# Up-projection phase: convolution drains placed ahead of the weight splits on the Scalar and Vector engines, a shorter split lead, and an earlier load of the sixth down-projection sum tile

A Trainium2 kernel in raw Bass, reviewed for correctness before it was run.

## The reference

~~~python
import jax, jax.numpy as jnp
from jax import lax
import numpy as np
D_MODEL = 1024
BATCH = 1
SEQ = 512
DEPTH = 1
GLA_HEADS = 4
GLA_QK = D_MODEL // 2
GLA_V = D_MODEL
GLA_DK = GLA_QK // GLA_HEADS
GLA_DV = GLA_V // GLA_HEADS
GLA_LOWRANK = 16
GLA_LOGIT_NORM = 16.0
HGRN_EXPAND = 128
HGRN_HEADS = D_MODEL // HGRN_EXPAND
HGRN_K = D_MODEL
HGRN_V = D_MODEL
HGRN_DV = HGRN_V // HGRN_HEADS
D_FF = ((8 * D_MODEL // 3 + 255) // 256) * 256
CONV_W = 3
CHUNK = 64
EPS = 1e-6
IN_SIZES = (GLA_QK, GLA_QK, GLA_V, GLA_V, GLA_LOWRANK,
            HGRN_K, HGRN_K, HGRN_V, HGRN_V, D_MODEL, D_MODEL)
D_IN = sum(IN_SIZES)
kernel_name = "hybrid_gla_hgrn2_convffn_adaln"
def rmsnorm(x, w):
    x32 = x.astype(jnp.float32)
    return x32 * lax.rsqrt(jnp.mean(x32 * x32, axis=-1, keepdims=True) + EPS) * w.astype(jnp.float32)
def chunk_gated_linear_attn(q, k, v, log_g, scale):
    B, T, H, dk = q.shape
    dv = v.shape[-1]
    N = T // CHUNK
    def blk(t):
        return t.astype(jnp.float32).reshape(B, N, CHUNK, H, t.shape[-1]).transpose(0, 3, 1, 2, 4)
    q, k, v, log_g = blk(q) * scale, blk(k), blk(v), blk(log_g)
    b = jnp.cumsum(log_g, axis=3)
    b_ref = b[..., CHUNK // 2 - 1:CHUNK // 2, :]
    b_last = b[..., -1:, :]
    causal = jnp.tril(jnp.ones((CHUNK, CHUNK), dtype=bool))
    scores = jnp.einsum('bhnik,bhnjk->bhnij', q * jnp.exp(b - b_ref), k * jnp.exp(b_ref - b))
    scores = jnp.where(causal, scores, 0.0)
    o_intra = jnp.einsum('bhnij,bhnjv->bhniv', scores, v)
    chunk_state = jnp.einsum('bhnjk,bhnjv->bhnkv', k * jnp.exp(b_last - b), v)
    chunk_decay = jnp.exp(b_last[..., 0, :])
    def step(S, inp):
        d, u = inp
        return d[..., None] * S + u, S
    _, S_prev = lax.scan(step, jnp.zeros((B, H, dk, dv), jnp.float32),
                         (jnp.moveaxis(chunk_decay, 2, 0), jnp.moveaxis(chunk_state, 2, 0)))
    S_prev = jnp.moveaxis(S_prev, 0, 2)
    o_inter = jnp.einsum('bhnik,bhnkv->bhniv', q * jnp.exp(b), S_prev)
    return (o_intra + o_inter).transpose(0, 2, 3, 1, 4).reshape(B, T, H, dv)
def token_mixer(h, w_in, w_gk2, b_gk2, gla_norm_w, lb, hgrn_norm_w, w_out):
    B, T, _ = h.shape
    proj = h @ w_in
    idx = np.cumsum(np.array(IN_SIZES))[:-1].tolist()
    gq, gk, gv, gg, glr, hq, hf, hi, hg, ma, mb = jnp.split(proj, idx, axis=-1)
    def heads(t, n):
        return t.reshape(B, T, n, t.shape[-1] // n)
    log_alpha = jax.nn.log_sigmoid((glr @ w_gk2 + b_gk2).astype(jnp.float32)) / GLA_LOGIT_NORM
    o_a = chunk_gated_linear_attn(heads(gq, GLA_HEADS), heads(gk, GLA_HEADS), heads(gv, GLA_HEADS),
                                  heads(log_alpha, GLA_HEADS), GLA_DK ** -0.5)
    y_a = (rmsnorm(o_a, gla_norm_w) * jax.nn.silu(heads(gg, GLA_HEADS))).reshape(B, T, GLA_V)
    sf = jax.nn.sigmoid(hf.astype(jnp.float32))
    f = lb + (1.0 - lb) * sf
    key = (1.0 - lb) * jax.nn.sigmoid(-hf.astype(jnp.float32))
    o_b = chunk_gated_linear_attn(heads(jax.nn.silu(hq), HGRN_HEADS), heads(key, HGRN_HEADS),
                                  heads(hi, HGRN_HEADS), heads(jnp.log(f), HGRN_HEADS), HGRN_EXPAND ** -0.5)
    y_b = (rmsnorm(o_b, hgrn_norm_w) * jax.nn.silu(heads(hg, HGRN_HEADS))).reshape(B, T, HGRN_V)
    merged = jax.nn.sigmoid(ma) * y_a + jax.nn.sigmoid(mb) * y_b
    return merged @ w_out
def conv_ffn(h, w_up, conv_w, conv_b, w_down):
    u = h @ w_up
    u = lax.conv_general_dilated(u, conv_w[:, None, :].astype(u.dtype), window_strides=(1,),
                                 padding=[(CONV_W - 1, 0)],
                                 dimension_numbers=('NWC', 'WIO', 'NWC'),
                                 feature_group_count=2 * D_FF) + conv_b
    gate, up = jnp.split(u, 2, axis=-1)
    return (jax.nn.silu(gate) * up) @ w_down
def setup_inputs(seed: int = 0) -> dict:
    key = jax.random.key(seed)
    ks = jax.random.split(key, 20)
    def nrm(k, shape, scale):
        return jax.random.normal(k, shape, jnp.float32) * scale
    return {
        "x": nrm(ks[0], (BATCH, SEQ, D_MODEL), 1.0),
        "c": nrm(ks[1], (BATCH, D_MODEL), 1.0),
        "w_ada": nrm(ks[2], (DEPTH, D_MODEL, 6 * D_MODEL), 0.5 * D_MODEL ** -0.5),
        "b_ada": nrm(ks[3], (DEPTH, 6 * D_MODEL), 0.02),
        "norm_mix_w": 1.0 + nrm(ks[4], (DEPTH, D_MODEL), 0.02),
        "w_in": nrm(ks[5], (DEPTH, D_MODEL, D_IN), D_MODEL ** -0.5),
        "w_gk2": nrm(ks[6], (DEPTH, GLA_LOWRANK, GLA_QK), GLA_LOWRANK ** -0.5),
        "b_gk2": nrm(ks[7], (DEPTH, GLA_QK), 0.1),
        "gla_norm_w": 1.0 + nrm(ks[8], (DEPTH, GLA_DV), 0.02),
        "hgrn_lb": nrm(ks[9], (DEPTH + 1, HGRN_K), 0.1),
        "hgrn_norm_w": 1.0 + nrm(ks[10], (DEPTH, HGRN_DV), 0.02),
        "w_out": nrm(ks[11], (DEPTH, D_MODEL, D_MODEL), D_MODEL ** -0.5),
        "norm_ffn_w": 1.0 + nrm(ks[12], (DEPTH, D_MODEL), 0.02),
        "w_up": nrm(ks[13], (DEPTH, D_MODEL, 2 * D_FF), D_MODEL ** -0.5),
        "conv_w": nrm(ks[14], (DEPTH, CONV_W, 2 * D_FF), CONV_W ** -0.5),
        "conv_b": nrm(ks[15], (DEPTH, 2 * D_FF), 0.02),
        "w_down": nrm(ks[16], (DEPTH, D_FF, D_MODEL), D_FF ** -0.5),
        "final_norm_w": 1.0 + nrm(ks[17], (D_MODEL,), 0.02),
    }
def reference(x, c, w_ada, b_ada, norm_mix_w, w_in, w_gk2, b_gk2, gla_norm_w, hgrn_lb,
              hgrn_norm_w, w_out, norm_ffn_w, w_up, conv_w, conv_b, w_down, final_norm_w):
    out_dtype = x.dtype
    lb_all = jnp.cumsum(jax.nn.softmax(hgrn_lb.astype(jnp.float32), axis=0), axis=0)
    c_act = jax.nn.silu(c.astype(jnp.float32))
    h_res = x
    for l in range(DEPTH):
        ada = c_act @ w_ada[l] + b_ada[l]
        sh_a, sc_a, g_a, sh_f, sc_f, g_f = [t[:, None, :] for t in jnp.split(ada, 6, axis=-1)]
        h = rmsnorm(h_res, norm_mix_w[l]) * (1.0 + sc_a) + sh_a
        h_res = h_res + g_a * token_mixer(h, w_in[l], w_gk2[l], b_gk2[l], gla_norm_w[l],
                                          lb_all[l], hgrn_norm_w[l], w_out[l])
        h = rmsnorm(h_res, norm_ffn_w[l]) * (1.0 + sc_f) + sh_f
        h_res = h_res + g_f * conv_ffn(h, w_up[l], conv_w[l], conv_b[l], w_down[l])
    return rmsnorm(h_res, final_norm_w).astype(out_dtype)
_drawn_inputs = setup_inputs
def setup_inputs(seed=0):
    import zlib
    import numpy as np
    out = dict(_drawn_inputs(seed))
    spreads = {}
    factors = {'b_ada': 2.736,
     'norm_mix_w': 8.0,
     'w_gk2': 2.728,
     'b_gk2': 8.0,
     'gla_norm_w': 27.145,
     'hgrn_lb': 8.0,
     'hgrn_norm_w': 22.985,
     'norm_ffn_w': 22.748,
     'conv_b': 21.99,
     'final_norm_w': 8.503}
    for name, (base, spread) in spreads.items():
        noise = np.random.default_rng([zlib.crc32(name.encode()), seed]).standard_normal(out[name].shape)
        drawn = base * np.exp(spread * noise) if base else spread * noise
        out[name] = __import__('jax').numpy.asarray(drawn.astype(out[name].dtype))
    for name, factor in factors.items():
        out[name] = (out[name] * factor).astype(out[name].dtype)
    return out
~~~

## The kernel before

This version passed the check below.

Parts that the change does not touch are left out, as marked.

~~~python
from contextlib import ExitStack
import concourse.bass as bass
from concourse import mybir
F32 = mybir.dt.float32
F32R = mybir.dt.float32r
BF16 = mybir.dt.bfloat16
U32 = mybir.dt.uint32
ALU = mybir.AluOpType
ACT = mybir.ActivationFunctionType
P = 128
D = 1024
T = 512
KT = D // P
TT = T // P
CHUNK = 64
NCH = T // CHUNK
GROUPS = 4
D_FF = 2816
FT = D_FF // P
GLA_QK, GLA_V, LOWRANK = 512, 1024, 16
GLA_DV = GLA_V // GROUPS
HGRN_DV = 128
LOGIT_NORM = 16.0
SCALE2 = 1.0 / 128
EPS = 1e-6
GQ, GK, GV, GG = 0, GLA_QK, 2 * GLA_QK, 2 * GLA_QK + GLA_V
GLR = GG + GLA_V
HQ = GLR + LOWRANK
HF, HI, HG, MA, MB = (HQ + i * D for i in range(1, 6))
VALUES = [(GV, 256), (GV + P, 256), (HI, 256), (HI + P, 256)]
REST = [(HF, 256), (HF + P, 256), (GG, 256), (GG + P, 256), (MA, 256), (MA + P, 256),
        (HQ, 256), (HQ + P, 256), (HG, 256), (HG + P, 256), (MB, 256), (MB + P, 256)]
UNITS = [(GQ, P), (GK, P)] + VALUES + REST
NU = len(UNITS)
S_A, S_HQ, S_B = 8, 12, 14
RING, RAW = 6, 3
PIECES = KT // 2
QUADS = [("A", 0), ("A", 1), ("A", 2), ("B", 0), ("B", 1), ("B", 2)]
PAIRS = len(QUADS) // 2
G11, GS1, GS2, GS4, GS3, G21, GA22 = range(7)
G_PASSES = ([(0, G11), (0, G21), (1, G11)] + [(0, p) for p in (GS1, GS2, GS4, GS3)] + [(1, G21), (0, GA22)]
            + [(1, p) for p in (GS1, GS2, GS4, GS3)] + [(2, G11), (1, GA22)]
            + [(2, p) for p in (GS1, GS2, GS4, GS3, G21, GA22)])
G_UNITS = [(q, p, i) for q, p in G_PASSES for i in range(2)]
NG = len(G_UNITS)
G_TILES = [(q, p, b) for q, p in G_PASSES if p in (GS4, GS3, G21, GA22) for b in range(2)]
NT = len(G_TILES)
G_STASHED = (G11, GS1, GS2)
G_SUM = 4
G_BLOCK = {G11: 0, GS1: 0, GS2: G_SUM, GA22: G_SUM, GS3: 1, GS4: 2, G21: 3}
G_PLACES = ((0, 2, 3, 1, 0), (4, 2, 3, 1, 0), (1, 2, 3, 0, 1))
G_FREED = {(1, 3): (0, G21), (1, 2): (0, GS4), (1, 1): (0, GS3), (2, 0): (1, G21), (2, 2): (1, GS4), (2, 1): (1, GS3),
           (2, 3): (1, GA22)}
G_X, G_Y, G_Z = ((6, 7), (4, 5), (6, 7)), (0, 1), (2, 3)
LEFT0 = 4
RUNS = ((0, 1, 6, 7, 12, 13), tuple(range(8)) + (12, 13), tuple(range(8)) + (12, 13), tuple(range(NU)))
EXEC = [(g, n) for g in range(GROUPS) for n in RUNS[g]]
SPLIT_AT = ({1: ((0, 6),), 6: ((0, 7), (1, 2)), 7: ((0, 12), (1, 3)), 12: ((0, 13), (1, 4)), 13: ((1, 0), (1, 1))},
# ... lines 59 to 64 left out
SPLITS = [(0, 0), (0, 1)] + [m for g in range(GROUPS) for n in RUNS[g] for m in SPLIT_AT[g].get(n, ())]
FIRST = PIECES + NG
U_OUT = FIRST + len(EXEC)
U_UP = U_OUT + KT
AHEAD_PAIRS, DUOS = 2, 8
TAIL_PAIRS = FT - AHEAD_PAIRS - 2 * DUOS
M1, M2, M3, M4, M5, M6, M7 = range(7)
DUO_SEQ = [(p, e) for d in range(DUOS) for p, e in ((M5, d), (M4, d - 1), (M1, d), (M3, d), (M6, d), (M2, d), (M7, d))
           if e >= 0] + [(M4, DUOS - 1)]
U_DUO = U_UP + 2 * AHEAD_PAIRS
U_TAIL = U_DUO + len(DUO_SEQ)
U_DOWN = U_TAIL + 2 * TAIL_PAIRS
LAST_DUO = DUOS - 1
H_HALF, T_HALF = KT // 2, T // 2
RING_ORDER = (M1, M3, M2)
assert U_OUT % RING == 0 and sorted(SPLITS[:-2]) == sorted(EXEC)
B_PROJ, B_MISC, B_STATE, B_O = 0, 2, 4, 6
V_BANKS = (0, 1, 4, 5)
OUT_BANKS = (0, 1, 4, 5)
LAST_BANKS = (5, 3)
SUM_BANK = 0
TAKE_AFTER = (1, 3)
MISC_Z = 2
MISC_T = (2, 2, 3)
MISC_S = (3, 3, 2)
O_B = (6, 7, 2, 3)
GROUP_STATES = 3 * (TT - 1)
CARRIED = (TT - 1) * P
EARLY, EARLIER = 3 * P, 2 * P
M_LO = (3, 3, 4, 4, 4, 4, 5, 6)
V_BADA, V_NMIX, V_NFFN, V_CONVB, V_LB, V_BGK = 0, 48, 56, 64, 108, 124
V_TAP0, V_TAP1, V_TAP2 = 128, 172, 256
SUMS_AFTER = {0: 1, 2: 2, 4: 3}
TURN_IN = {1: 1, 3: 2, 5: 3}
X_DVE = 2 * (TT - 1)
NP = FT // 2
COLS = D // 2
TOKS = T // 2
PASSES = ("11x11", "s1xt1", "s2xt2", "s4x22", "s3xt3", "12x21", "22xt4")
P11, PT1, PT2, P22, PT3, P21, PT4 = range(7)
WU = (NP + 1) // 2
DOWN = [(p, i) for p in (P11, PT1, PT2, P22, PT3, P21, PT4) for i in range(WU)]
ND = len(DOWN)
LAST = ND - 3
A_RANGES = ((0, 4), (4, 8), (8, NP))
A_RANGES_FIRST = ((2, 4), (4, 8), (8, NP))
A_SLOTS = 4
BANKS_X, BANKS_Y, BANKS_Z = (6, 7), (2, 3), (4, 5)
BANKS_OF = {P11: BANKS_X, PT1: BANKS_Y, PT2: BANKS_X, P22: BANKS_Y, PT3: BANKS_X, P21: BANKS_Z, PT4: BANKS_X}
OPENS = (P11, PT1, P21)
# ... lines 115 to 125 left out
A_UNITS = a_units()
A_AT = {(p, k): m for m, (p, q, k0, k1, j0, j1) in enumerate(A_UNITS) for k in range(k0, k1)}
A_OF = {(p, q): m for m, (p, q, k0, k1, j0, j1) in enumerate(A_UNITS)}
FOLDS = ((P11, 0, 0, True), (PT1, 1, 1, False), (PT2, 0, 1, False), (P22, 0, 1, False), (PT3, 1, 1, False),
         (P21, 0, 0, True))
FOLD_AT = {place(p, WU - 1) + RING: n for n, (p, i, half, plus) in enumerate(FOLDS)}
WEIGHED = [(0, 1), (1, 1), (2, 1), (3, 1), (0, 0), (1, 0), (2, 0), (3, 0)]
def slot(u):
    return u % RING
def raw_index(u):
    return u - FIRST - (len(DUO_SEQ) if u >= U_TAIL else 0)
def raw_slot(u):
    return raw_index(u) % RAW
def raw_count(u):
    return raw_index(u) // RAW + 1
def duo_at(p, d):
    return U_DUO + DUO_SEQ.index((p, d))
def duo_pair(d):
    return AHEAD_PAIRS + 2 * d
def gate_bank(d):
    return 4 * ((d + 1) % 2)
def up_bank(d):
    return gate_bank(d) + 2
def ring_unit(n):
    return duo_at(RING_ORDER[n % 3], n // 3)
def next_units(i):
    return (range(3, 4), range(4, 6), range(6, 8), range(8, 10))[i] if i < 4 else range(i + RING, i + RING + 1)
def last_of(parity, n):
    return n - 1 if (n - 1) % 2 == parity else n - 2
TAIL_BANKS = [gate_bank(DUOS + h) + b for h in range(2) for b in (2, 3, 0, 1)][:2 * TAIL_PAIRS]
TAIL_TILES = (4, 5, 2, 0, 3, 1, 4, 5)
def convs():
    out = []
    for d in range(-1, DUOS):
        f = duo_pair(d)
        for b, (bank, ch) in enumerate(((up_bank(d), FT + f), (up_bank(d) + 1, FT + f + 1),
                                        (gate_bank(d), f), (gate_bank(d) + 1, f + 1))):
            out.append((bank, ch, b, max(f - 1 + b % 2, 0)))
    for m, bank in enumerate(TAIL_BANKS):
# ... lines 165 to 168 left out
CONVS = convs()
UP_BANKS = (gate_bank(-1), up_bank(-1), gate_bank(-1) + 1, up_bank(-1) + 1)
CONV_TAIL = 2 * AHEAD_PAIRS + 4 * DUOS
assert len(CONVS) == 2 * FT
def conv_duo(d):
    return 2 * AHEAD_PAIRS + 4 * d
def convs_before(bank, n):
# ... lines 176 to 190 left out
def g_slot(j):
    return (j + 4) % RING
def bank_of(g, n):
    return B_PROJ + exec_of(g, n) % 2
# ... lines 195 to 220 left out
G_OUTS = (GS4, GS3, G21, GA22)
STASH_AT = {g_end(q, p) + RING + {(0, G11): 2, (1, G11): 6, (2, G11): 0}.get((q, p), -1): (q, p)
            for q, p in G_PASSES if p in G_STASHED}
FOLD_STEP = {g_end(q, p) + RING + {(0, G21): 2}.get((q, p), -(p == GS3)): (q, p) for q, p in G_PASSES if p in (GS4, GS3, G21)}
WEIGH_STEP = {g_end(q, p) + RING + {(0, G21): 4}.get((q, p), -(p == GS3)): (q, p) for q, p in G_PASSES if p in G_OUTS}
SIG_STEP = {j + 1: at for j, at in WEIGH_STEP.items()}
COMB_HI_STEP = {4: (0,), 6: (1,), 8: (2, 3)}
COMB_LO_STEP = {4: 0, 7: 1, 8: 2, 9: 3}
FIRST_SUM_STEP = {4: 0, 17: 1, 29: 2}
SUM_STEP = {2: (0, 1), 6: (2,), 8: (3,)}
assert len(STASH_AT) == 3 * PAIRS and len(FOLD_STEP) == 3 * PAIRS and len(WEIGH_STEP) == 4 * PAIRS
ADA_STEPS = {0: (7, 7), 1: (1, 2, 3, 3, 4, 4, 5, 6, 6), 2: (1, 2, 3, 3, 4, 4, 5, 6, 6),
             3: (1, 2, 3, 3, 4, 4, 5, 6, 8, 9, 10, 11)}
ADA_AT = [(g, n) for g in range(GROUPS) for n in ADA_STEPS[g]]
# ... lines 235 to 237 left out
def build(nc, x, c, w_ada, b_ada, norm_mix_w, w_in, w_gk2, b_gk2, gla_norm_w, hgrn_lb, hgrn_norm_w,
          w_out, norm_ffn_w, w_up, conv_w, conv_b, w_down, final_norm_w, out):
    ctx = ExitStack()
    with ctx:
        def sem(name):
            return ctx.enter_context(nc.semaphore(name))
        def sbuf(stack):
            def alloc(name, shape, dt=F32):
                return stack.enter_context(nc.sbuf_tensor(name, shape, dt))
            return alloc
        sb = sbuf(ctx)
        row_start = sb("row_start", [P, 96])
        raw = sb("raw", [P, RAW, KT, P])
        w_hi = sb("w_hi", [P, RING, KT, P], F32R)
        w_lo = sb("w_lo", [P, RING, KT, P], F32R)
        h_hi = sb("h_hi", [P, KT, T], F32R)
        h_lo = sb("h_lo", [P, KT, T], F32R)
# ... lines 255 to 362 left out
        gf_dram = nc.dram_tensor("gf_dram", [D], F32, kind="Internal").ap()
        h21_dram = nc.dram_tensor("h21_dram", [P, H_HALF, T_HALF], F32, kind="Internal").ap()
        xT_dram = nc.dram_tensor("xT_saved_dram", [P, KT, T], F32, kind="Internal").ap()
        ps = ctx.enter_context(nc.psum_tensor("ps", [P, 8, T], F32))
# ... lines 367 to 477 left out
        gate_made = sem("gate_made")
        t_in = sem("t_in")
        r22_in = sem("r22_in")
        r21_in = [sem(f"r21_in{i}") for i in range(RAW)]
        t_added = [sem(f"t_added{i}") for i in range(WU)]
        r_added = [sem(f"r_added{i}") for i in range(RAW)]
        s1_made = sem("s1_made")
        s2_made = sem("s2_made")
# ... lines 486 to 503 left out
        w1_made, ring_in, b12_in = qd_made, (c_in, nw_in), (xT_out, xT_back)
        w_added, w3_added, h21_moved = (w_lr_in, gk2_in), (rows_in, gf_saved), ada_in[0]
        def y1_kept(d):
            return kept, 2 * len(STASH_AT) + 4 * d + 1
# ... lines 508 to 513 left out
        def c12_made(d):
            return corner, 2 * len(FOLD_STEP) + 3 * d + 1
        def c11_made(d):
            return corner, 2 * len(FOLD_STEP) + 3 * d + 2
        def c22_made(d):
            return corner, 2 * len(FOLD_STEP) + 3 * d + 3
        def n_hi(k):
            return n_hi_made, 2 * k + 1
        def h2_made(k):
            return n_hi_made, 2 * k + 2
        def sum_made(n):
            return s_sum, GROUPS * TT + n + 1
        def sum_high(n):
            return s_hi, KT + n + 1
        def sum_low(n):
            return s_lo, KT + n + 1
        h21_high, h21_low = (s_hi, KT + 5), (s_lo, KT + 5)
        h21_out, h21_in = (h21_moved, 8 * GROUPS * KT + 16), (h21_moved, 8 * GROUPS * KT + 32)
        t_last_in = h21_moved, 8 * GROUPS * KT + 48
        def first_made(d):
            return w1_made, 6 * GROUPS + d + 1
        def ring_loaded(n):
            return ring_in[n % 2], (16, 32)[n % 2] + 16 * (n // 2 + 1)
        def b12_loaded(d):
            return b12_in[d % 2], 16 + 16 * (d // 2 + 1)
        def second_made(d):
            return w_added[d % 2], (16, 64)[d % 2] + 32 * (d // 2) + 16
        def fourth_made(d):
            return w_added[d % 2], (16, 64)[d % 2] + 32 * (d // 2) + 32
        def third_made(d):
            return w3_added[d % 2], (16 * 8, 16)[d % 2] + 16 * (d // 2 + 1)
# ... lines 545 to 615 left out
        def wide(ap, i):
            return ap.rearrange("p k c -> p (k c)").rearrange("p (a b) -> p a b", b=COLS)[:, 0:len(pairs(i))]
        def t_sum(i):
            if i < 4:
                return hres[:, 2 * i:2 * i + 2]
# ... lines 621 to 631 left out
        def ring_tile(n):
            return raw_quarter(U_DUO - 3) if n % 2 else quarter(p0[:])
        def sum_tile(d):
            return quarter(n_tmp[:]) if d % 2 else raw_quarter(U_DUO - 2)
        def b12_tile(d):
            return raw_quarter(U_DUO - 1) if d % 2 else quarter(conv[:, 4:6])
        def duo_source(p, d):
            if p in RING_ORDER:
                return ring_tile(3 * d + RING_ORDER.index(p))
            return b12_tile(d) if p == M7 else sum_tile(d)
        def ring_quarter(ring, u):
            return ring[:, slot(u)].rearrange("p (k i) c -> p k (i c)", i=2)
# ... lines 644 to 687 left out
        def _(sp):
# ... lines 689 to 717 left out
            def unit_load(g, n):
                c0, step = UNITS[n]
                u = split_of(g, n)
                load(u, win_v[:, :, g * step + c0:g * step + c0 + P],
                     raw_free[u - FIRST] if u < FIRST + RAW else u - RAW + 1)
            def ada_load(r):
                if r >= GROUPS * KT:
# ... lines 725 to 749 left out
            for q, k in ((1, 3), (1, 2), (1, 1), (2, 0), (2, 2), (2, 1), (2, 3)):
                for i in range(2):
                    block_load(q, k, i)
            for g, n in SPLITS[:RAW]:
                unit_load(g, n)
            ada_load(0)
            ada_load(1)
            def group_loads(g):
                for n in RUNS[g]:
                    for m in SPLIT_AT[g].get(n, ()):
                        u = split_of(*m) + RAW
                        if u < U_OUT:
                            unit_load(*SPLITS[u - FIRST])
# ... lines 763 to 766 left out
            def out_load(j):
                load(U_OUT + j, wout_v[:, :, j * P:(j + 1) * P], U_OUT + j - RAW + 1)
            for m in SPLITS[:2]:
                unit_load(*SPLITS[split_of(*m) + RAW - FIRST])
            for g in range(GROUPS):
                group_loads(g)
# ... lines 773 to 782 left out
            for m in range(2 * AHEAD_PAIRS):
                up_load(U_UP + m, m // 2, m % 2, U_UP + m - RAW + 1)
            def b12_load(d):
                if d >= 2:
                    sp.wait_ge(lo_made, duo_at(M7, d - 2) + 1)
                elif d == 1:
                    sp.wait_ge(lo_made, U_DUO)
                else:
                    sp.wait_ge(m_lo_made, M_LO[-1])
                sp.dma_start(b12_tile(d), up_rows(0, d, 1)).then_inc(b12_in[d % 2], 16)
            def ring_load(n):
# ... lines 794 to 796 left out
                elif n == 1:
                    sp.wait_ge(lo_made, U_DUO - 2)
                if n % 3 == 2:
                    sp.wait_ge(*first_made(d))
# ... lines 801 to 805 left out
            sp.wait_ge(*h2_made(KT - 1))
            sp.dma_start(h21_dram, h_block(0, 1)).then_inc(h21_moved, 16)
            for d in range(DUOS):
                if d + 1 < DUOS:
                    b12_load(d + 1)
                for n in range(3 * d + 2, min(3 * d + 5, 3 * DUOS)):
                    ring_load(n)
            def tail_load(m):
                u = U_TAIL + m
                free = (ring_unit(last_of(1, 3 * DUOS)), duo_at(M4, last_of(0, DUOS)), duo_at(M7, last_of(1, DUOS)))[m] if m < RAW else u - RAW
                up_load(u, FT - TAIL_PAIRS + m // 2, m % 2, free + 1)
            for m in range(RAW):
                tail_load(m)
            sp.wait_ge(lo_made, ring_unit(last_of(0, 3 * DUOS)) + 1)
            sp.wait_ge(*h21_out)
            sp.dma_start(quarter(p0[:]), h21_dram).then_inc(h21_moved, 16)
            def down_rows(k_half, i, cols_):
                f0 = k_half * NP + 2 * i
                return wdown_v[f0:f0 + len(pairs(i)), :, cols_].rearrange("f p n -> p f n")
            left, right = slice(0, COLS), slice(COLS, D)
            def t_load(i):
                sp.dma_start(t_sum(i), down_rows(0, i, left)).then_inc(t_in if i < WU - 1 else h21_moved, 16)
            sp.wait_ge(proj_done, duo_at(M5, LAST_DUO) + 1)
            t_load(0)
            t_load(1)
            sp.wait_ge(lo_made, duo_at(M4, last_of(1, DUOS)) + 1)
            t_load(4)
            tail_load(3)
            if TAIL_PAIRS > 2:
                tail_load(4)
            sp.wait_ge(proj_done, duo_at(M6, LAST_DUO) + 1)
            t_load(2)
            t_load(3)
            for m in range(5, 2 * TAIL_PAIRS):
                tail_load(m)
            for i in range(WU):
                u = U_DOWN + i
                if i == RAW:
                    sp.wait_ge(*c11_made(last_of(0, DUOS)))
                    t_load(5)
                sp.wait_ge(lo_made, u - RAW + 1)
                sp.dma_start(wide(raw[:, raw_slot(u)], i), down_rows(0, i, left)).then_inc(raw_in[raw_slot(u)], 16)
            sp.dma_start(fw_b[:], final_norm_w.rearrange("(a d) -> a d", a=1).to_broadcast([P, D])).then_inc(fw_in, 16)
            for i in (3, 4, 5, 0, 1, 2):
                if i >= 3:
                    sp.wait_ge(prod_made, FT)
                else:
                    sp.wait_ge(lo_made, U_DOWN + WU)
                sp.dma_start(t_three(i), down_rows(1, i, right)).then_inc(r22_in, 16)
            for i in range(WU):
                sp.wait_ge(lo_made, U_DOWN + place(PT3, i) + 1)
                if i >= RAW:
                    sp.wait_ge(r21_in[i % RAW], 16 * (i // RAW))
                sp.dma_start(t_three(i), down_rows(1, i, left)).then_inc(r21_in[i % RAW], 16)
            for t in range(TT - 1):
                sp.wait_ge(fin_made, t + 1)
# ... lines 862 to 868 left out
        def _(pool):
# ... lines 870 to 975 left out
            def first_sum(d):
                pool.wait_ge(*b12_loaded(d))
                pool.wait_ge(*ring_loaded(3 * d))
                if d >= 2:
                    pool.wait_ge(lo_made, duo_at(M4, d - 2) + 1)
                elif d == 1:
                    pool.wait_ge(n_lo_made, KT)
                    pool.wait_ge(*h2_made(KT - 1))
                else:
                    pool.wait_ge(lo_made, U_DUO - 1)
                pool.tensor_tensor(sum_tile(d), b12_tile(d), ring_tile(3 * d), ALU.add).then_inc(w1_made, 1)
            def third_sum(d):
                pool.wait_ge(*first_made(d))
                pool.dma_start(b12_tile(d), up_rows(1, d, 1), accum_op=ALU.add).then_inc(w3_added[d % 2], 16)
            def second_sum(d):
                pool.wait_ge(lo_made, duo_at(M5, d) + 1)
                pool.dma_start(sum_tile(d), up_rows(1, d, 1), accum_op=ALU.add).then_inc(w_added[d % 2], 16)
            def fourth_sum(d):
                pool.wait_ge(lo_made, duo_at(M6, d) + 1)
                pool.dma_start(sum_tile(d), up_rows(1, d, 0), accum_op=ALU.add).then_inc(w_added[d % 2], 16)
            def gated_pair(pair, gate, up):
# ... lines 997 to 1002 left out
            def gated_duo(d, i):
                gated_pair(duo_pair(d) + i, conv_duo(d) + 2 + i, conv_duo(d) + i)
            first_sum(0)
            third_sum(0)
            second_sum(0)
            for d in range(DUOS):
                fourth_sum(d)
                if d + 1 < DUOS:
                    first_sum(d + 1)
                    third_sum(d + 1)
                if d >= 1:
                    gated_duo(d - 2, 0)
                    gated_duo(d - 2, 1)
                if d + 1 < DUOS:
                    second_sum(d + 1)
            pool.wait_ge(proj_done, duo_at(M3, LAST_DUO) + 1)
            pool.dma_start(gf_b[:], gf_dram.rearrange("(a d) -> a d", a=1).to_broadcast([P, D])).then_inc(gf_in, 16)
            gated_duo(LAST_DUO - 1, 0)
            gated_duo(LAST_DUO - 1, 1)
            def add_rows(dst, k_half, i, cols_, done):
                f0 = k_half * NP + 2 * i
                pool.dma_start(dst, wdown_v[f0:f0 + len(pairs(i)), :, cols_].rearrange("f p n -> p f n"),
                               accum_op=ALU.add).then_inc(done, 16)
            left, right = slice(0, COLS), slice(COLS, D)
            pool.wait_ge(t_in, 16 * (WU - 1))
            for i in range(WU):
                if i == WU - 1:
                    pool.wait_ge(*t_last_in)
                add_rows(t_sum(i), 0, i, right, t_added[i])
            gated_duo(LAST_DUO, 0)
            gated_duo(LAST_DUO, 1)
            for j in range(TAIL_PAIRS):
                gated_pair(FT - TAIL_PAIRS + j, CONV_TAIL + 2 * j, CONV_TAIL + 2 * j + 1)
            for i in range(WU):
                pool.wait_ge(lo_made, U_DOWN + place(PT1, i) + 1)
                add_rows(t_sum(i), 1, i, right, t_added[i])
            for i in range(WU):
                pool.wait_ge(lo_made, U_DOWN + place(PT2, i) + 1)
                add_rows(t_sum(i), 1, i, left, t_added[i])
            for i in range(WU):
                pool.wait_ge(lo_made, U_DOWN + place(P22, i) + 1)
                if i >= RAW:
                    pool.wait_ge(r_added[i % RAW], 16 * (i // RAW))
                add_rows(t_three(i), 0, i, right, r_added[i % RAW])
        @block.scalar
        def _(act):
# ... lines 1049 to 1060 left out
            def block_hi(j):
# ... lines 1062 to 1070 left out
                if j < 2:
                    pass
                elif j < RING:
                    act.wait_ge(proj_done, PIECES)
                else:
                    act.wait_ge(proj_done, PIECES + j - RING + 1)
                act.activation(wide_w(w_hi, j), flat(block_at(q, G_BLOCK[p], i)), ACT.Copy).then_inc(hi_made, 1)
            def comb_high(a):
# ... lines 1079 to 1357 left out
            for k in range(KT):
# ... lines 1359 to 1361 left out
                act.activation(prod[:, KT + k], n_tmp[:, k % 2], ACT.Identity, bias=ada[:, 24 + k:25 + k]
                               ).then_inc(n_hi_made, 1)
            def conv_unit(n):
                bank, ch, tile, pairs_made = CONVS[n]
                if pairs_made:
                    act.wait_ge(prod_made, pairs_made)
                act.activation(conv[:, tile], ps[:, bank], ACT.Identity, bias=vecs[:, V_CONVB + ch:V_CONVB + ch + 1],
                               scale=vecs[:, V_TAP2 + ch:V_TAP2 + ch + 1]).then_inc(conv_a, 1)
            def silu_unit(n):
                act.wait_ge(conv_made, n + 1)
                act.activation(conv[:, CONVS[n][2]], conv[:, CONVS[n][2]], ACT.Silu).then_inc(gate_made, 1)
            def duo_hi(p, d):
                u = duo_at(p, d)
                if p == M5:
                    act.wait_ge(*first_made(d))
                elif p == M6:
                    act.wait_ge(*second_made(d))
                elif p == M4:
                    act.wait_ge(*fourth_made(d))
                elif p == M7:
                    act.wait_ge(*third_made(d))
                else:
                    n = 3 * d + RING_ORDER.index(p)
                    act.wait_ge(*ring_loaded(n))
                act.wait_ge(proj_done, u - RING + 1)
                act.activation(ring_quarter(w_hi, u), duo_source(p, d), ACT.Copy).then_inc(hi_made, 1)
            def sum_hi(n):
                act.wait_ge(*sum_made(n))
                if n == 3:
                    act.wait_ge(proj_done, U_DUO)
                act.activation(s_high[n], s_full[n], ACT.Copy, scale=-1.0 if n == 1 else 1.0).then_inc(s_hi, 1)
            def left_high(m):
# ... lines 1394 to 1406 left out
            def down_hi(j):
# ... lines 1408 to 1412 left out
                elif p in (PT1, PT2, PT4):
                    act.wait_ge(t_added[i], {PT1: 16, PT2: 32, PT4: 48}[p]
                                + (g_added(PAIRS - 1) if i < 4 else 0))
                    src = t_sum(i)
                else:
                    if p == PT3:
                        act.wait_ge(r_added[i % RAW], 16 * (i // RAW + 1))
                    elif p == P22:
                        act.wait_ge(r22_in, 16 * WU)
                    else:
                        act.wait_ge(r21_in[i % RAW], 16 * (i // RAW + 1))
                    src = t_three(i)
                act.wait_ge(proj_done, u - 5)
# ... lines 1426 to 1437 left out
            def scaled(t):
                weighed = prod[:, 2 * t:2 * t + 2].rearrange("p a b -> p (a b)")
                act.activation(weighed, weighed, ACT.Copy, scale=frs[:, t:t + 1]).then_inc(fin_made, 1)
            def next_hi(u):
                if u >= U_DOWN:
                    down_hi(u - U_DOWN)
                elif u >= U_TAIL or u < U_DUO:
                    split_u(u)
                else:
                    duo_hi(*DUO_SEQ[u - U_DUO])
            next_hi(U_DUO)
            act.wait_ge(ht_done, TT)
            sum_hi(0)
            next_hi(U_DUO + 1)
            sum_hi(1)
            sum_hi(2)
            next_hi(U_DUO + 2)
            def keep(dst, src):
                act.activation(dst, src, ACT.Copy).then_inc(kept, 1)
            for i, (p, d) in enumerate(DUO_SEQ):
                u = U_DUO + i
                act.wait_ge(proj_done, u + 1)
                if p == M5:
                    if d >= 2:
                        act.wait_ge(*c22_made(d - 2))
                    keep(y1_tile(d), y_of(d))
                elif p == M1:
                    if d >= 2:
                        act.wait_ge(*c11_made(d - 2))
                    keep(x1_tile(d), x_of(d))
                elif p == M6:
                    if d:
                        act.wait_ge(*c12_made(d - 1))
                    keep(u1_tile, x_of(d))
                elif p == M7:
                    if d:
                        act.wait_ge(*c22_made(d - 1))
                    keep(u2_kept[:], x_of(d))
                    if d == LAST_DUO:
                        act.wait_ge(*h21_in)
                        act.activation(h_part(h_hi, 0, 1), quarter(p0[:]), ACT.Copy).then_inc(s_hi, 1)
                if i == 0:
                    sum_hi(3)
                for j in next_units(i):
                    next_hi(U_DUO + j)
                if p == M5 and d:
                    silu_unit(conv_duo(d - 2) + 3)
                elif p == M3:
                    if d:
                        act.wait_ge(*c22_made(d - 1))
                    conv_unit(conv_duo(d - 1))
                elif p == M6:
                    conv_unit(conv_duo(d - 1) + 1)
                elif p == M2:
                    if d:
                        act.wait_ge(*c11_made(d - 1))
                    conv_unit(conv_duo(d - 1) + 2)
                elif p == M7:
                    conv_unit(conv_duo(d - 1) + 3)
                    silu_unit(conv_duo(d - 1) + 2)
                elif p == M4 and d == LAST_DUO:
                    silu_unit(conv_duo(d - 1) + 3)
                    act.wait_ge(*c22_made(d))
                    conv_unit(conv_duo(d))
                    conv_unit(conv_duo(d) + 1)
            last = 2 * TAIL_PAIRS - 1
            for m in range(2 * TAIL_PAIRS):
                act.wait_ge(proj_done, U_TAIL + m + 1)
                if m == last:
                    left_high(0)
                elif m != last - 1:
                    next_hi(U_TAIL + m + RING)
                if m == 0:
                    act.wait_ge(*c11_made(LAST_DUO))
                    conv_unit(conv_duo(LAST_DUO) + 2)
                    conv_unit(conv_duo(LAST_DUO) + 3)
                    silu_unit(conv_duo(LAST_DUO) + 2)
                    silu_unit(conv_duo(LAST_DUO) + 3)
                    act.wait_ge(lo_made, duo_at(M7, last_of(0, DUOS)) + 1)
                conv_unit(CONV_TAIL + m)
                if m % 2:
                    silu_unit(CONV_TAIL + m - 1)
                if m == last - 1:
                    act.wait_ge(*h21_low)
                    act.activation(first_two(p0_hi[:]), left_of(P11, 0, 2), ACT.Copy).then_inc(p_first_hi, 1)
            left_high(1)
            down_hi(4)
            left_high(2)
            down_hi(5)
            for j in range(WU, ND):
                for m, a in enumerate(A_UNITS):
                    if a[4] == j:
# ... lines 1530 to 1555 left out
        def _(dve):
# ... lines 1557 to 2049 left out
            def down_lo(j):
                p, i = DOWN[j]
                u = U_DOWN + j
                src = wide(raw[:, raw_slot(u)], i) if p == P11 else t_sum(i) if p in (PT1, PT2, PT4) else t_three(i)
                dve.wait_ge(hi_made, u + 1)
                dve.tensor_tensor(wide(w_lo[:, slot(u)], i), src, wide(w_hi[:, slot(u)], i).bitcast(F32), ALU.subtract
# ... lines 2056 to 2091 left out
            def fold(n):
                p, i, half, plus = FOLDS[n]
                dve.wait_ge(proj_done, U_DOWN + place(p, WU - 1) + 1)
                dve.wait_ge(fin_step, 4 * n)
                for b in range(2):
# ... lines 2097 to 2104 left out
            def inverse(t, count):
# ... lines 2106 to 2109 left out
                dve.reciprocal(frs[:, t:t + 1], frs[:, t:t + 1]).then_inc(frs_made, 1)
            def next_lo(u):
                if u >= U_DOWN:
                    down_lo(u - U_DOWN)
                elif u >= U_TAIL or u < U_DUO:
                    split_lo(u, u + 1)
                else:
                    duo_lo(*DUO_SEQ[u - U_DUO])
            def h_sum(n, a, b, op):
                if n:
# ... lines 2120 to 2122 left out
            h_sum(0, h_block(1, 1), h_block(0, 1), ALU.subtract)
            next_lo(U_DUO)
            h_sum(1, h_block(0, 0), s_full[0], ALU.add)
            sum_lo(0)
            h_sum(2, s_full[1], h_block(1, 0), ALU.subtract)
            next_lo(U_DUO + 1)
            sum_lo(1)
            sum_lo(2)
            dve.wait_ge(*h21_out)
            h_sum(3, h_block(0, 0), h_block(0, 1), ALU.subtract)
            next_lo(U_DUO + 2)
            for i, (p, d) in enumerate(DUO_SEQ):
                u = U_DUO + i
                if p == M4:
                    dve.wait_ge(proj_done, u + 1)
                    dve.wait_ge(*x1_kept(d))
                    dve.tensor_tensor(c11_of(d), x1_tile(d), z_of(d), ALU.add).then_inc(corner, 1)
                    dve.wait_ge(*u2_taken(d))
                    dve.wait_ge(*c11_made(d))
                    dve.scalar_tensor_tensor(out=z_of(d), in0=u2_kept[:], scalar=-1.0, in1=y1_tile(d),
                                             op0=ALU.mult, op1=ALU.subtract).then_inc(corner, 1)
                if p == M7 and d == LAST_DUO:
                    dve.wait_ge(*h21_high)
                    dve.tensor_tensor(h_part(h_lo, 0, 1), quarter(p0[:]), h_part(h_hi, 0, 1).bitcast(F32), ALU.subtract
                                      ).then_inc(s_lo, 1)
                if i == 0:
                    sum_lo(3)
                for j in next_units(i):
                    next_lo(U_DUO + j)
                if p == M2:
                    dve.wait_ge(proj_done, u + 1)
                    dve.wait_ge(*u1_kept(d))
                    dve.scalar_tensor_tensor(out=y_of(d), in0=y_of(d), scalar=-1.0, in1=u1_tile,
                                             op0=ALU.mult, op1=ALU.subtract).then_inc(corner, 1)
                if p in (M3, M6, M2, M7):
                    taps(conv_duo(d - 1) + (M3, M6, M2, M7).index(p))
                elif p == M4 and d == LAST_DUO:
                    taps(conv_duo(d))
                    taps(conv_duo(d) + 1)
            last = 2 * TAIL_PAIRS - 1
            for m in range(2 * TAIL_PAIRS):
                if m == last:
                    left_low(0)
                elif m != last - 1:
                    next_lo(U_TAIL + m + RING)
                if m == 0:
                    taps(conv_duo(LAST_DUO) + 2)
                    taps(conv_duo(LAST_DUO) + 3)
                taps(CONV_TAIL + m)
                if m == last - 1:
                    dve.wait_ge(p_first_hi, 1)
                    dve.tensor_tensor(first_two(p0_lo[:]), left_of(P11, 0, 2), first_two(p0_hi[:]).bitcast(F32), ALU.subtract
                                      ).then_inc(p_first_lo, 1)
            left_low(1)
            down_lo(4)
            left_low(2)
            dve.wait_ge(gf_in, 16)
            dve.wait_ge(fw_in, 16)
            dve.wait_ge(ht_made, TT)
            s1(0)
            down_lo(5)
            s1(1)
            s1(2)
            after = {place(PT1, 1): (s2, 0), place(PT1, 3): (s2, 1), place(PT1, 5): (s2, 2),
                     place(PT2, 0): (s4, 0), place(PT2, 2): (s4, 1), place(PT2, 4): (s4, 2),
                     place(P22, 0): (s3, 0), place(P22, 2): (s3, 1), place(P22, 4): (s3, 2)}
            for j in range(WU, ND):
                for m, a in enumerate(A_UNITS):
                    if a[4] == j:
# ... lines 2192 to 2214 left out
        def _(pe):
# ... lines 2216 to 2575 left out
            def duo_unit(p, d):
                u = duo_at(p, d)
                pe.wait_ge(lo_made, u + 1)
                if p == M5:
                    if d:
                        pe.wait_ge(conv_made, max(convs_before(up_bank(d) + i, conv_duo(d)) for i in range(2)))
                    pe.wait_ge(*sum_low(0))
                elif p == M1 and d:
                    pe.wait_ge(conv_made, max(convs_before(gate_bank(d) + i, conv_duo(d)) for i in range(2)))
                elif p == M3:
                    pe.wait_ge(*y1_kept(d))
# ... lines 2587 to 2611 left out
            for p, d in DUO_SEQ[:-1]:
                duo_unit(p, d)
            pe.wait_ge(lo_made, U_TAIL + 1)
            pe.wait_ge(conv_made, convs_before(TAIL_BANKS[0], CONV_TAIL))
            tail_half(0, H_HALF, KT)
            duo_unit(*DUO_SEQ[-1])
            pe.wait_ge(*h21_low)
            tail_half(0, 0, H_HALF).then_inc(proj_done, 1)
            for m in range(1, 2 * TAIL_PAIRS):
                pe.wait_ge(lo_made, U_TAIL + m + 1)
                pe.wait_ge(conv_made, convs_before(TAIL_BANKS[m], CONV_TAIL + m))
                unit(U_TAIL + m, TAIL_BANKS[m]).then_inc(proj_done, 1)
            def down(j, b, k, start, stop):
                p, i = DOWN[j]
# ... lines 2626 to 2667 left out
_INS = ["x", "c", "w_ada", "b_ada", "norm_mix_w", "w_in", "w_gk2", "b_gk2", "gla_norm_w", "hgrn_lb",
        "hgrn_norm_w", "w_out", "norm_ffn_w", "w_up", "conv_w", "conv_b", "w_down", "final_norm_w"]
def kernel(**inputs):
# ... lines 2671 to 2675 left out
    for name in _INS:
        a = np.ascontiguousarray(inputs[name])
        arrays[f"in_{name}_dram"] = a
        args.append(nc.dram_tensor(f"in_{name}_dram", a.shape, mybir.dt.from_np(a.dtype), kind="ExternalInput").ap())
    out = nc.dram_tensor("out_dram", (1, T, D), F32, kind="ExternalOutput").ap()
# ... lines 2681 to 2684 left out
~~~

## The change

The change lets each finished PSUM bank be drained by the convolution sooner. In every step of the duo sequence but the last (M4 of the last duo), and in every step of the tail, the Scalar engine runs `conv_unit` and the Vector engine runs `taps` before they split the next weight unit. To pay for this, `next_units` runs five units ahead instead of six, with a gentler ramp at the start, and the tail issues `U_TAIL + m + 5` up to `m = 6`. The load of `t_sum(5)` moves ahead of the later tail loads and joins `t_in`, so Pool needs only one wait before it adds the right-hand rows.

~~~diff
--- before.py
+++ after.py
@@ -148,9 +148,15 @@
     return gate_bank(d) + 2
 def ring_unit(n):
     return duo_at(RING_ORDER[n % 3], n // 3)
 def next_units(i):
-    return (range(3, 4), range(4, 6), range(6, 8), range(8, 10))[i] if i < 4 else range(i + RING, i + RING + 1)
+    if i == 0:
+        return range(3, 4)
+    if i == 1:
+        return range(4, 6)
+    if i < 8:
+        return range(i + 4, i + 5)
+    return range(12, 14) if i == 8 else range(i + 5, i + 6)
 def last_of(parity, n):
     return n - 1 if (n - 1) % 2 == parity else n - 2
 TAIL_BANKS = [gate_bank(DUOS + h) + b for h in range(2) for b in (2, 3, 0, 1)][:2 * TAIL_PAIRS]
 TAIL_TILES = (4, 5, 2, 0, 3, 1, 4, 5)
@@ -528,9 +534,8 @@
         def sum_low(n):
             return s_lo, KT + n + 1
         h21_high, h21_low = (s_hi, KT + 5), (s_lo, KT + 5)
         h21_out, h21_in = (h21_moved, 8 * GROUPS * KT + 16), (h21_moved, 8 * GROUPS * KT + 32)
-        t_last_in = h21_moved, 8 * GROUPS * KT + 48
         def first_made(d):
             return w1_made, 6 * GROUPS + d + 1
         def ring_loaded(n):
             return ring_in[n % 2], (16, 32)[n % 2] + 16 * (n // 2 + 1)
@@ -823,14 +828,16 @@
                 f0 = k_half * NP + 2 * i
                 return wdown_v[f0:f0 + len(pairs(i)), :, cols_].rearrange("f p n -> p f n")
             left, right = slice(0, COLS), slice(COLS, D)
             def t_load(i):
-                sp.dma_start(t_sum(i), down_rows(0, i, left)).then_inc(t_in if i < WU - 1 else h21_moved, 16)
+                sp.dma_start(t_sum(i), down_rows(0, i, left)).then_inc(t_in, 16)
             sp.wait_ge(proj_done, duo_at(M5, LAST_DUO) + 1)
             t_load(0)
             t_load(1)
             sp.wait_ge(lo_made, duo_at(M4, last_of(1, DUOS)) + 1)
             t_load(4)
+            sp.wait_ge(*c11_made(last_of(0, DUOS)))
+            t_load(5)
             tail_load(3)
             if TAIL_PAIRS > 2:
                 tail_load(4)
             sp.wait_ge(proj_done, duo_at(M6, LAST_DUO) + 1)
@@ -839,11 +846,8 @@
             for m in range(5, 2 * TAIL_PAIRS):
                 tail_load(m)
             for i in range(WU):
                 u = U_DOWN + i
-                if i == RAW:
-                    sp.wait_ge(*c11_made(last_of(0, DUOS)))
-                    t_load(5)
                 sp.wait_ge(lo_made, u - RAW + 1)
                 sp.dma_start(wide(raw[:, raw_slot(u)], i), down_rows(0, i, left)).then_inc(raw_in[raw_slot(u)], 16)
             sp.dma_start(fw_b[:], final_norm_w.rearrange("(a d) -> a d", a=1).to_broadcast([P, D])).then_inc(fw_in, 16)
             for i in (3, 4, 5, 0, 1, 2):
@@ -1023,12 +1027,10 @@
                 f0 = k_half * NP + 2 * i
                 pool.dma_start(dst, wdown_v[f0:f0 + len(pairs(i)), :, cols_].rearrange("f p n -> p f n"),
                                accum_op=ALU.add).then_inc(done, 16)
             left, right = slice(0, COLS), slice(COLS, D)
-            pool.wait_ge(t_in, 16 * (WU - 1))
+            pool.wait_ge(t_in, 16 * WU)
             for i in range(WU):
-                if i == WU - 1:
-                    pool.wait_ge(*t_last_in)
                 add_rows(t_sum(i), 0, i, right, t_added[i])
             gated_duo(LAST_DUO, 0)
             gated_duo(LAST_DUO, 1)
             for j in range(TAIL_PAIRS):
@@ -1477,13 +1479,9 @@
                         act.wait_ge(*h21_in)
                         act.activation(h_part(h_hi, 0, 1), quarter(p0[:]), ACT.Copy).then_inc(s_hi, 1)
                 if i == 0:
                     sum_hi(3)
-                for j in next_units(i):
-                    next_hi(U_DUO + j)
-                if p == M5 and d:
-                    silu_unit(conv_duo(d - 2) + 3)
-                elif p == M3:
+                if p == M3:
                     if d:
                         act.wait_ge(*c22_made(d - 1))
                     conv_unit(conv_duo(d - 1))
                 elif p == M6:
@@ -1493,8 +1491,13 @@
                         act.wait_ge(*c11_made(d - 1))
                     conv_unit(conv_duo(d - 1) + 2)
                 elif p == M7:
                     conv_unit(conv_duo(d - 1) + 3)
+                for j in next_units(i):
+                    next_hi(U_DUO + j)
+                if p == M5 and d:
+                    silu_unit(conv_duo(d - 2) + 3)
+                elif p == M7:
                     silu_unit(conv_duo(d - 1) + 2)
                 elif p == M4 and d == LAST_DUO:
                     silu_unit(conv_duo(d - 1) + 3)
                     act.wait_ge(*c22_made(d))
@@ -1504,18 +1507,19 @@
             for m in range(2 * TAIL_PAIRS):
                 act.wait_ge(proj_done, U_TAIL + m + 1)
                 if m == last:
                     left_high(0)
-                elif m != last - 1:
-                    next_hi(U_TAIL + m + RING)
                 if m == 0:
                     act.wait_ge(*c11_made(LAST_DUO))
                     conv_unit(conv_duo(LAST_DUO) + 2)
                     conv_unit(conv_duo(LAST_DUO) + 3)
+                    act.wait_ge(lo_made, duo_at(M7, last_of(0, DUOS)) + 1)
+                conv_unit(CONV_TAIL + m)
+                if m != last:
+                    next_hi(U_TAIL + m + 5)
+                if m == 0:
                     silu_unit(conv_duo(LAST_DUO) + 2)
                     silu_unit(conv_duo(LAST_DUO) + 3)
-                    act.wait_ge(lo_made, duo_at(M7, last_of(0, DUOS)) + 1)
-                conv_unit(CONV_TAIL + m)
                 if m % 2:
                     silu_unit(CONV_TAIL + m - 1)
                 if m == last - 1:
                     act.wait_ge(*h21_low)
@@ -2146,30 +2150,30 @@
                     dve.tensor_tensor(h_part(h_lo, 0, 1), quarter(p0[:]), h_part(h_hi, 0, 1).bitcast(F32), ALU.subtract
                                       ).then_inc(s_lo, 1)
                 if i == 0:
                     sum_lo(3)
-                for j in next_units(i):
-                    next_lo(U_DUO + j)
                 if p == M2:
                     dve.wait_ge(proj_done, u + 1)
                     dve.wait_ge(*u1_kept(d))
                     dve.scalar_tensor_tensor(out=y_of(d), in0=y_of(d), scalar=-1.0, in1=u1_tile,
                                              op0=ALU.mult, op1=ALU.subtract).then_inc(corner, 1)
                 if p in (M3, M6, M2, M7):
                     taps(conv_duo(d - 1) + (M3, M6, M2, M7).index(p))
-                elif p == M4 and d == LAST_DUO:
+                for j in next_units(i):
+                    next_lo(U_DUO + j)
+                if p == M4 and d == LAST_DUO:
                     taps(conv_duo(d))
                     taps(conv_duo(d) + 1)
             last = 2 * TAIL_PAIRS - 1
             for m in range(2 * TAIL_PAIRS):
                 if m == last:
                     left_low(0)
-                elif m != last - 1:
-                    next_lo(U_TAIL + m + RING)
                 if m == 0:
                     taps(conv_duo(LAST_DUO) + 2)
                     taps(conv_duo(LAST_DUO) + 3)
                 taps(CONV_TAIL + m)
+                if m != last:
+                    next_lo(U_TAIL + m + 5)
                 if m == last - 1:
                     dve.wait_ge(p_first_hi, 1)
                     dve.tensor_tensor(first_two(p0_lo[:]), left_of(P11, 0, 2), first_two(p0_hi[:]).bitcast(F32), ALU.subtract
                                       ).then_inc(p_first_lo, 1)
~~~

## The check

The check is the build for the chip, then a run in the instruction-level simulator with its race detector on. The run must end, and the outputs must be finite and agree with the reference within bounds. The ways it can end:

A. it passes
B. a data race: two accesses to the same memory (SBUF, PSUM or DRAM) that nothing orders, a PSUM bank conflict among them
C. a semaphore race: a wait that different increments can meet, or an increment or clear that is not ordered with a wait and can change what the wait sees
D. deadlock or hang: instructions wait on each other for ever, whether the build finds the cycle, the simulator stops, or the run times out
E. NaN or inf turns up in an output or on the way
F. wrong values: finite, but they differ from the reference by more than the check allows
G. a read of memory that was never written or still holds another tile's data, or an access out of bounds
H. the build refuses the kernel: no space, an operand or instruction that the hardware rules do not allow, or a check of the builder such as low-precision accumulation
I. the chip stops the program with an error

## The review, before the run

Constants: FT = 22, TAIL_PAIRS = 4, `DUO_SEQ` has 56 entries, U_TAIL = U_DUO+56, U_DOWN = U_TAIL+8. Below, units are numbered from U_DUO. For d ≥ 1, M5(d) is 7d−1, followed by M4(d−1), M1, M3, M6, M2, M7.

**Unit coverage.** Step 0 makes 3 and step 1 makes 4 and 5. Steps 2–7 make 6–11, step 8 makes 12 and 13, and steps 9–55 make 14–60. The tail makes U_TAIL+5 to U_TAIL+11 = U_DOWN+3 for m = 0..6. `down_hi(4)` and `down_hi(5)` follow as before. Nothing is skipped or repeated, and both engines keep the same order, so the `hi_made` and `lo_made` counts still name the right unit.

**Ring slots.** Unit i+5 needs unit i−1 finished on PE. Act has already waited `proj_done, u + 1` for step i. At step 8, unit 13 needs unit 7. Safe.

**New cycle risk: conv before split.** At M3(d), step i, `conv_unit(conv_duo(d-1))` needs `prod_made` 2d−1, which comes from `gated_duo(d-2, 0)`.
- Pool reaches that after `fourth_sum(d)` (lo of M6(d), unit i+1), `first_sum(d+1)` and `third_sum(d+1)`.
- `first_sum(d+1)` needs lo of M4(d−1), unit i−2, and the loads of b12(d+1) and ring unit 3d+3. Those wait on units no later than about i.
- Lo units up to i+4 exist before this conv. The last silu it needs is at M7(d−1), which is earlier.
- For d = 1, step 9 has units up to 13. No cycle.

**Sources of the next unit.** M1(d) now makes M5(d+1), which needs `first_made(d+1)`. M7(d) makes M6(d+1), which needs `second_made(d+1)` and so lo of M5(d+1), already made. M3(d) makes M4(d), which needs `fourth_made(d)`. All are reachable.

**Act against DVE within a step.** Act runs conv, hi, silu; DVE runs taps, lo. `taps` needs `conv_a`, lo needs hi, and silu needs earlier taps. At tail m = 0, Act issues three convs, then hi, then both silus, and DVE runs its three taps first. No loop.

**Tail and `t_sum(5)`.** This place deserves the least trust. `conv_unit(CONV_TAIL + 2)` reuses tile 2, so it must wait for `gated_duo(LAST_DUO, 0)`. Pool does that only after the t loads.
- With the old load position, `t_load(5)` sat behind lo of U_TAIL+7. That unit is now made at m = 2, after this conv, and would have closed a cycle.
- The change moves the load. SP now needs lo of M4(7) (unit 55, made at step 50), `c11_made(6)` (DVE step 49), lo of U_TAIL and U_TAIL+1, and `proj_done` of M6(7). All come before tail m = 0.
- The same SP order still delivers `tail_load(3)` and `tail_load(4)` for steps 54 and 55.

**Storage of `t_sum(5)`.** The guard `c11_made(last_of(0, DUOS))` is kept. It matches the last read of the even `x1_tile`, in `c11_of(d)`. The body of `t_sum` for i = 5 is not shown. If its tile had another later user, the earlier load would race.

**`t_in` count.** Six loads of 16 give 96 = `16 * WU`, the full total, so no partial completion can satisfy the wait. The Trainium skill's DMA page says only the full count means the data has landed. `t_last_in` loses its definition and its visible use together.

**Raw slots in the tail.** U_TAIL+5 needs lo of U_TAIL+2, U_TAIL+7 needs U_TAIL+4, and U_DOWN+3 needs U_DOWN. Each is at least two trips earlier.

**Conv tiles and banks.**
- The wait on lo of M7(6) still precedes the write of tile 4, which was `b12_tile`.
- `c22_made` and `c11_made` still precede the conv reads of the corner banks.
- PE's `conv_made` waits keep their numbers, because the conv order is unchanged.
- The hidden `pairs_made` of the first tail conv must be at most 16, because the last duo's silus now follow it. Tiles 4 and 5 are not held by the last duo, which supports that.

**Numerics.** No operand, scale or accumulation order changes. No new memory is read.

Chances: A 88%, B 4%, C 1%, D 4%, E 0.5%, F 1%, G 0.5%, H 0.5%, I 0.5%.
Forecast: A

## The result

The version passed the check. It also gave the right result on a Trainium2 chip.

## Which parts matter

Each of these was run through the same check:

- the change without its part at lines 827 to 833 (from `sp.dma_start(t_sum(i), down_rows(0, i, left)).then_inc(t_in if i < WU `) of the kernel before: deadlocked ("DeadlockException: Deadlock detected! / simulate(): machine quiescent with 18 timeline(s) still parked — deadlock: /   core 0 I-2538: parked on SemWait { wait: SyncWait { sync_type: semaphore, id: 245, ant_name: Some("prod_made"), wait_mode: sem_ge_imm, wait_value: Some(17), wait_reg: None }, receive_overhead_ns: 8 }")
- the change without its part at lines 1514 to 2151 (from `silu_unit(conv_duo(LAST_DUO) + 2)`) of the kernel before: failed with a data race ("RaceCondition: Single-core race (core 0) / WRITE(w_lo) without proper synchronization with prior op WRITE(w_lo) which is DVE instruction #542, but this WRITE is only synchronized with DVE instructions through #539. / Prior Instruction I-3969 : DVE TensorTensor wait:S[hi_made]>=106 out=[dt.float32r@w_lo_set+3072:[[6144, 128], [1, 1024]]] in=[dt.float32@raw_set:[[3072, 128], [1, 1024]], dt.float32@w_hi_set+3072:[[6144, 128], [1, 1024]]] op=AluOpType.subtract  update:S[lo_made]++1")

## Why

The readings below assume that each listed run put back only the lines it names and kept the rest of the change.

**Load of `t_sum(5)`.** In the tail, `U_TAIL + 7` is now split at m = 2, after `conv_unit(CONV_TAIL + m)` on Act and `taps(CONV_TAIL + m)` on DVE. `TAIL_TILES` gives m = 2 tile 2, a tile of the last duo. Its first pair is number 16, so its product raises `prod_made` to 17. Among the printed formulas, no duo conv asks for more than 16.

Pool makes that product in `gated_duo(LAST_DUO, 0)`, which stands after `pool.wait_ge(t_in, 16 * WU)`. SP's old `t_load(5)` stood behind a wait for the lo of `U_TAIL + 7`. Left there, it would close a ring: Act waits for Pool, Pool for SP, SP for DVE, and DVE for Act's conv. That exact variant was not run.

At its new place the load follows the wait for the lo of M4(7), unit 55, made at step 50. It also follows `sp.wait_ge(*c11_made(last_of(0, DUOS)))`, whose value DVE gives at step 49, M4(6). Both come before the tail.

**`t_in`.** WU is 6, so Pool waits for 96, and six loads of 16 give exactly that. In the run without lines 827 to 833, the early `t_load(5)` is gone, the late one stays deleted, and Pool still asks for 96. Five loads give 80. Pool stands before `gated_duo(LAST_DUO, 0)` in its own code, so the 17th product never comes. The message names that value: `ant_name: Some("prod_made")`, `wait_value: Some(17)`. This run proves that the moved load and the new count belong together. It does not test the ring above.

**Each split made once.** `next_units` gives unit 3 at step 0, units 4 and 5 at step 1, i + 4 for steps 2 to 7, units 12 and 13 at step 8, and then i + 5 up to unit 60. The tail continues from `U_TAIL + 5`, which is unit 61.

The run without lines 1514 to 2151 puts DVE's early loop back while the new loop after `taps` remains, so DVE splits each unit that `next_units` names twice. The named lines also reach into Act's tail, but the reported race comes from step 0, before the tail. U_DUO is 102, so `hi_made` >= 106 belongs to unit 105, which is `U_DUO + 3`, the only unit of step 0. Its ring slot is 105 % 6 = 3, which is offset 3072 in `w_lo`, as the message shows. Step 0 has no taps, so the second write follows the first with nothing to order them. The quoted message names the first write of that pair as the prior instruction; it does not print the second. In the passing version the loop stands once.

**Ring slots.** Step i makes unit i + 5 at most, in the slot of unit i − 1. Act has already waited `act.wait_ge(proj_done, u + 1)` for step i. At step 8 the slots are those of units 6 and 7. `duo_hi` also waits for `act.wait_ge(proj_done, u - RING + 1)` itself. With a lead of seven units that second wait would hold Act for unit i + 1, which the step's own wait does not cover; this was not run.

**Drain before split.** At M3(d), for d from 1 to 6, conv needs product 2d − 1, which Pool makes after `fourth_sum(d)` and `first_sum(d + 1)`. The first needs the lo of M6(d), the next unit, which was made several steps earlier. The second needs the lo of M4(d − 1), an earlier unit (for d = 1 to 6), and two loads whose SP waits are partly left out. In the printed lines, no split behind this conv is needed by it.

**Not settled.** The runs do not show each reordering on its own, nor whether earlier drains save time. The tile behind `t_sum(5)` lies in lines left out. Its earlier load rests on the kept `c11_made` wait and on the race detector's pass.

## On a chip

The version also gave the right result on a Trainium2 chip, so the simulator's pass held there. The results shown do not say whether every timing of the accumulating DMAs into `t_sum` was met. The Trainium skill's DMA page says nothing holds the destination bytes between such a DMA's read and its write, so the order of these accesses rests on the `t_in`, `t_added` and `lo_made` waits in the code.

## The review in hindsight

The forecast of A was right. The deciding step was on `t_sum(5)`: the review saw that `conv_unit(CONV_TAIL + 2)` needs a product that Pool makes only after the t loads, and that the old load position would now wait on a split placed behind that conv. It then checked that the waits it listed around the new position are met before the tail. The deadlock in the run without the load's move stopped on `prod_made` at 17, the same dependency, though there the load was missing and not late.

The count of units ("Nothing is skipped or repeated") also mattered. The run in which DVE's loop stood twice failed with a race on `w_lo`.

The review left two points open because their lines are left out: the storage of `t_sum(5)` and the `pairs_made` values of the tail convs. The pass fits what it inferred about both, and the value 17 fits its reading of `conv_unit(CONV_TAIL + 2)`. No real flaw shows.

## What to carry to other kernels

When a drain moves ahead of a producer step, list what the drain waits for and follow it through every engine and queue. A load that the drain depends on and that waits on the delayed step must move too, or the engines close a ring. When a load changes place or semaphore, add up all increments on the new semaphore against the new wait: five loads of 16 cannot meet a wait for 96. When a loop is moved within one engine's program, check that it stands exactly once, because a second copy can write the same ring slot with nothing to order the two, as it did here.
